# A change to a kernel

A Trainium2 kernel in raw Bass. Each change is traced through the code before it is run; then its result is given, and at the end why.

## The inputs

From the reference program:

~~~python
D_MODEL = 1024
BATCH = 1
SEQ = 256
DEPTH = 2
N_MEM = 256
D_FF = 2816
EPS = 1e-6
GLA_HEADS = 4
GLA_DK = D_MODEL // 2 // GLA_HEADS
GLA_DV = D_MODEL // GLA_HEADS
GLA_GATE_RANK = 16
GLA_GATE_TAU = 16.0
GLA_CHUNK = 64
MLA_HEADS = 8
MLA_Q_RANK = 384
MLA_KV_RANK = 256
MLA_NOPE = 128
MLA_ROPE = 64
MLA_DV = 128
ROPE_BASE = 10000.0
Q_BLOCK = 128
MEM_HEADS = 4
MEM_DH = 128
MEM_Q_WIDTH = MEM_HEADS * MEM_DH
MIX_WIDTH = D_MODEL + MEM_Q_WIDTH
GLA_WIDTHS = (GLA_HEADS * GLA_DK, GLA_HEADS * GLA_DK, GLA_HEADS * GLA_DV,
              GLA_GATE_RANK, GLA_HEADS * GLA_DV, MEM_Q_WIDTH)
GLA_IN = sum(GLA_WIDTHS)
GLA_SPLITS = tuple(int(c) for c in np.cumsum(GLA_WIDTHS)[:-1])
MLA_WIDTHS = (MLA_Q_RANK, MLA_KV_RANK, MLA_ROPE, MEM_Q_WIDTH)
MLA_IN = sum(MLA_WIDTHS)
MLA_SPLITS = tuple(int(c) for c in np.cumsum(MLA_WIDTHS)[:-1])
N_GLA = (DEPTH + 1) // 2
N_MLA = DEPTH // 2
DEPTH_2 = 1
D_MIX = D_MODEL
D_LRU = D_MIX // 2
LRU_HEADS = 8
CONV_WIDTH = 4
LRU_C = 8.0
def setup_inputs(seed=0):
    out = dict(first_inputs(seed))
    for name, value in second_inputs(seed + 1).items():
        if name != "x":
            out[name + "_2"] = value
    return out
def setup_inputs(seed=0):
    import zlib
    import numpy as np
    out = dict(_drawn_inputs(seed))
    spreads = {}
    factors = {'ffn1_norm': 3.083,
     'ffn2_norm': 3.936,
     'mem_norm': 7.709,
     'memq_norm': 8.0,
     'memk_norm': 8.0,
     'gla_out_norm': 4.093,
     'mla_q_norm': 8.0,
     'mla_kv_norm': 8.0,
     'mla_qn_norm': 8.0,
     'mla_qr_norm': 8.0,
     'mla_kn_norm': 8.0,
     'mla_kr_norm': 8.0,
     'norm1_g_2': 4.01,
     'conv_b_2': 3.542,
     'lru_ba_f_2': 29.041,
     'lru_bx_f_2': 27.014,
     'lru_ba_b_2': 33.028,
     'lru_bx_b_2': 21.443,
     'norm2_g_2': 4.974,
     'normf_g_2': 22.856}
    for name, (base, spread) in spreads.items():
        noise = np.random.default_rng([zlib.crc32(name.encode()), seed]).standard_normal(out[name].shape)
        drawn = base * np.exp(spread * noise) if base else spread * noise
        out[name] = __import__('jax').numpy.asarray(drawn.astype(out[name].dtype))
    for name, factor in factors.items():
        out[name] = (out[name] * factor).astype(out[name].dtype)
    return out
~~~

## The kernel

This version passes the check below. Parts that the changes do not touch are left out, as marked.

~~~python
from contextlib import ExitStack
import concourse.bass as bass
from concourse import mybir
import numpy as np
ALU = mybir.AluOpType
ACT = mybir.ActivationFunctionType
AX = mybir.AxisListType
F32 = mybir.dt.float32
F32R = mybir.dt.float32r
BF16 = mybir.dt.bfloat16
I32 = mybir.dt.int32
P = 128
D = 1024
KD = D // P
T = 256
TT = T // P
# ... lines 17 to 19 left out
CW = 256
# ... lines 21 to 28 left out
MEMW = EH * EDH
CAT = (D + MEMW) // P
DL = 512
CT = DL // P
CONV = 4
LRU_C = 8.0
# ... lines 35 to 41 stand in the diff
MIX_SLOTS = 4
NEG = -1.0e30
VROW = {}
def _pack(names):
    at = 0
    for name, n in names:
# ... lines 48 to 54 left out
C_ID, C_ONES, C_BLK, C_ROT, C_CAUSAL, C_GMASK, C_IOTA, C_PIDX, C_EPS, C_MEAN, C_SEL, C_PART = 0, 128, 256, 384, 512, 640, 768, 800, 801, 802, 930, 947
NCONST = 979
NFOUR = 256 + 2 * T
def constants():
# ... lines 59 to 73 left out
    c[:, C_IOTA:C_IOTA + CAP] = 1.0 + np.arange(CAP)
    c[:, C_PIDX] = 1.0 + i % CAP
    c[:, C_EPS] = EPS
    c[:, C_MEAN:C_MEAN + P] = 1.0 / D
    c[:, C_SEL:C_SEL + NE + 1] = (i % CAP)[:, None] == np.arange(NE + 1)[None, :]
    c[:, C_PART + NE] = 1.0 / D
# ... lines 80 to 94 left out
def program(nc, A, out):
    ctx = ExitStack()
    with ctx:
        def sem(name):
            return ctx.enter_context(nc.semaphore(name))
# ... lines 100 to 103 left out
        bulk, bulk_at = place("bulk", 10 * SLOT + ARENA)
# ... lines 105 to 123 left out
        ident, ones = cst[:, C_ID:C_ID + P], cst[:, C_ONES:C_ONES + P]
        blk, rotm = cst[:, C_BLK:C_BLK + P], cst[:, C_ROT:C_ROT + P]
        causal, gmask = cst[:, C_CAUSAL:C_CAUSAL + P], cst[:, C_GMASK:C_GMASK + P].bitcast(I32)
# ... lines 127 to 130 left out
        small = words(256)
        rrow = words(T)
# ... lines 133 to 154 left out
        def bank(b):
            return ps[:, b, :]
# ... lines 157 to 210 left out
        tile_done = sem("tile_done")
        act_out = sem("act_out")
        dve_out = sem("dve_out")
# ... lines 214 to 265 left out
        l_ic = sem("l_ic")
        late_loaded = [sem("late_loaded0"), sem("late_loaded1")]
        four_low = sem("four_low")
        odd_zero = sem("odd_zero")
        four_fold = sem("four_fold")
        lru_full = sem("lru_full")
# ... lines 272 to 277 stand in the diff
        r_aff = sem("r_aff")
        onehot_ready = sem("onehot_ready")
        gx_done = sem("gx_done")
        gx_half = sem("gx_half")
        xe_half = sem("xe_half")
        moe_ready = [sem(f"moe_ready{i}") for i in range(WIDES)]
# ... lines 284 to 302 left out
        def plan(name, bnk, eng):
            count[eng] += 1
            where[name] = (len(order), bnk, eng, count[eng])
            order.append(name)
        def done(name):
            return where[name][0] + 1
        def out_of(name):
            _, _, eng, n = where[name]
            return (act_out if eng == "act" else dve_out), n
        def tbank(name):
            return bank(where[name][1])
# ... lines 314 to 368 left out
        for i, nm in enumerate(["ncq", "nckv", "nkr"]):
# ... lines 370 to 422 left out
            plan(nm, g % 8, "dve")
            g += 1
        for i in range(CT):
            plan(f"fb{i}", i, "act")
        plan("lo", 0, "dve")
# ... lines 428 to 437 stand in the diff
            b = where[name][1]
            prev[name] = seen.get(b)
            seen[b] = name
        WOUT = ((4, 5, 0, 1, 2, 3), (4, 5, 0, 1, 2, 3))
        WOUT2 = (2, 3, 0, 1)
# ... lines 443 to 455 left out
        slot_no = {k: n for n, k in enumerate(mix_slots)}
        def mix_slot_free(eng, n):
# ... lines 458 to 479 left out
            eng.wait_ge(tile_done, done(task))
# ... lines 481 to 524 left out
        def mix_hi_part(key):
            kind, i = hi_home[split_no[key]]
            return ffnbuf if kind == "ffn" else slot(i) if kind == "ring" else view(i, SLOT)
        def view(off, n):
            assert off + n <= ARENA
            return arena[:, off:off + n]
        def flat(ap):
            return ap.rearrange("p a b -> p (a b)")
        def v3(off, a, b):
            return view(off, a * b).rearrange("p (a b) -> p a b", a=a)
        xT_lo = v3(6160, KD, T)
        hid_lo = view(8208, 4 * CW).rearrange("p (b j t) -> p b j t", b=2, j=2)
        PAR = (0, 0, 1, 1)
        def w_hi(f, b, i):
            return view((9232, 0)[1 - b if f == 3 else b] + i * SLOT, SLOT)
# ... lines 540 to 552 left out
        al_T = view(17408, T)
        alow_w = view(17664, KD * GRANK).rearrange("p (k c) -> p k c", k=KD)
        alow_hi = view(18048, KD * GRANK).rearrange("p (k c) -> p k c", k=KD)
        alpha_w = view(8208, GH * GDK)
# ... lines 557 to 562 left out
        gout = view(17792, GDV)
        resetm = memT.rearrange("p k t -> p (k t)")[:, 0:GH * T]
        cq, ckv, krt = v3(9216, 3, T), v3(9984, 2, T), view(10496, T)
        qn_T, qr_T = v3(10752, MH, T), v3(12800, MH // 2, T)
        kn_T = v3(13824, MH, T)
        rope_t = view(17424, 2 * T)
# ... lines 569 to 572 left out
        ul = view(8208, CT * 260).rearrange("p (c t) -> p c t", c=CT)
# ... lines 574 to 578 left out
        fc = view(14368, NFOUR)
        lw = view(16252, 16 * P).rearrange("p (m c n) -> p m c n", m=4, c=CT)
        ehid, ehT = [flat(xT)[:, i * HALF:(i + 1) * HALF] for i in (2, 3)]
        esilu = ehid
        eout = flat(xT)[:, 0:2 * HALF].rearrange("p (h n) -> p h n", h=2)
        E0 = 8 * SLOT
        aff = v3(E0, TT, NE)
        slot_rows = v3(E0 + 32, TT, NE + 1)
        S1 = v3(E0 + 72, TT, CAP)
        sge = v3(E0 + 136, TT, P)
        pe_T = v3(E0 + 392, TT, P)
        work = view(E0 + 136, T)
# ... lines 591 to 596 stand in the diff
        sel, mean_part = cst[:, C_SEL:C_SEL + NE + 1], cst[:, C_PART:C_PART + CAP]
        gain2 = small[:, 240:240 + KD]
        mhalf = small[:, 248:248 + TT]
        mem_rows = slot(8).rearrange("p (t d) -> p t d", t=TT)
        block = ctx.enter_context(nc.Block())
        def after(eng, used, f, c):
# ... lines 603 to 617 left out
        def _(sp):
            def w8(w, c0, n):
                return w.rearrange("(k p) n -> p k n", p=P)[:, :, c0:c0 + n]
            def gu_loads(f, c, b):
# ... lines 622 to 626 left out
                for i, w in enumerate((wg, wu)):
                    src = w.rearrange("(k p) n -> p k n", p=P)[:, :, bass.ds(c * CW, CW)]
                    landing = gate0_loaded if isinstance(c, int) and f == c == i == 0 else gu_ready[b]
                    sp.dma_start(slot(3 * b + i).rearrange("p (k n) -> p k n", k=KD), src).then_inc(landing, 16)
            def dn_load(f, c, b):
# ... lines 632 to 635 left out
                src = wd.rearrange("(j p) n -> p j n", p=P)[:, bass.ds(c * 2, 2), :]
                sp.dma_start(slot(3 * b + 2).rearrange("p (j n) -> p j n", j=2), src).then_inc(dn_ready[b], 16)
# ... lines 638 to 665 left out
            def mix_loads(n0, n1):
                for n in range(n0, n1):
# ... lines 668 to 674 left out
                    if what.startswith("memkv"):
                        dst, src = s.rearrange("p (k n) -> p k n", k=KD), w8(A["mem_w_kv"][int(what[-1])], i * CW, CW)
                    elif what == "gla":
                        dst, src = s.rearrange("p (k n) -> p k n", k=KD), w8(A["gla_w_in"][0], i, CW)
                    elif what == "mla":
                        dst, src = s.rearrange("p (k n) -> p k n", k=KD)[:, :, 0:i[1]], w8(A["mla_w_in"][0], i[0], i[1])
# ... lines 681 to 683 left out
                    elif what == "uq":
# ... lines 685 to 688 left out
                        for dst, c, width in parts[:-1]:
                            src = w8(A["mla_w_uq"][0], i * 384 + c, width)
                            sp.dma_start(dst, src).then_inc(mix_ready[n % MIX_SLOTS], 16)
                        dst, c, width = parts[-1]
                        src = w8(A["mla_w_uq"][0], i * 384 + c, width)
                    elif what == "ukv":
                        dst = s.rearrange("p (k n) -> p k n", k=2)
                        src = w8(A["mla_w_ukv"][0], i * D, D)
                    elif what == "win2":
                        dst, src = s.rearrange("p (k n) -> p k n", k=KD), w8(A["w_in_2"], i * CW, CW)
                    elif what == "wout2":
                        dst = s.rearrange("p (j n) -> p j n", j=2)
                        src = A["w_out_2"].rearrange("(c j p) n -> c p j n", p=P, j=2)[i]
                    else:
                        dst = s.rearrange("p (j n) -> p j n", j=2)
                        src = A["w_out"][int(what[-1])].rearrange("(c j p) n -> c p j n", p=P, j=2)[i]
                    sp.dma_start(dst, src).then_inc(mix_ready[n % MIX_SLOTS], 16)
            def expert_load(e, i, n):
                w = A[("w_gate_2", "w_up_2", "w_down_2")[i // 4]]
                w = w[bass.ds(e, 1)].rearrange("a k n -> (a k) n") if not isinstance(e, int) else w[e]
                if i < 8:
                    src = w.rearrange("(p k) n -> p (k n)", p=P)[:, (i % 4) * 2 * SLOT:(i % 4 + 1) * 2 * SLOT]
                else:
                    src = w.rearrange("(j p b) n -> j p (b n)", j=NJ, p=P)[i - 8]
                sp.dma_start(wide(wide_of(n)), src).then_inc(moe_ready[wide_of(n)], 16)
            sp.dma_start(ident, A["const"][:, C_ID:C_ID + P]).then_inc(ident_loaded, 16)
# ... lines 715 to 730 left out
            for i in range(12):
                if i in (0, 1):
                    sp.wait_ge(tile_done, done(f"fo{2 * i + 1}"))
                if i == 2:
                    sp.wait_ge(dn_used, NFFN * NCH)
                    sp.wait_ge(tile_done, done("li13"))
                    sp.dma_start(normf, A["normf_g_2"].partition_broadcast(P)).then_inc(normf_loaded, 16)
                    mix_loads(NMLA + 7, NMLA + 8)
                    sp.wait_ge(tile_done, done("lg3"))
                if i == 3:
                    sp.wait_ge(tile_done, done("fa3"))
                    sp.wait_ge(l_ic, 2)
                if i == 4:
                    sp.wait_ge(tile_done, done("fb3"))
# ... lines 745 to 831 left out
        def _(pe):
            def begin(name):
                if prev[name] is not None:
                    pe.wait_ge(*out_of(prev[name]))
            def end(ins):
                ins.then_inc(tile_done, 1)
# ... lines 838 to 842 left out
            def zero_y():
                for b in range(4, 8):
                    pe.matmul(bank(b), zero_bf[0:1, 0:P], zero_bf[0:1, :], start=True, stop=False,
                              skip_group_check=True)
            def ffn(f):
# ... lines 848 to 853 left out
                def gate_up_first(b):
                    if f:
                        pe.wait_ge(gu_split, NCH * f * 2 + 2)
                    for k in range(KD if f else 0):
                        if k % 2 == 0:
                            fed(n, k // 2)
                        for j in range(2):
                            for i in range(2):
                                y = ps[:, 2 * b + j, i * T:(i + 1) * T]
                                for m, (w_, x_) in enumerate(terms(b, i, j, k)):
                                    ins = pe.matmul(y, w_, x_, start=(k == i == m == 0), stop=(k == KD - 1 and m == 2),
                                                    skip_group_check=True)
                    for m, i in () if f else ((0, 0), (1, 0), (0, 1), (1, 1), (2, 0), (2, 1)):
# ... lines 867 to 872 left out
                        for k in range(KD):
# ... lines 874 to 879 left out
                            for j in range(2):
                                w_, x_ = terms(b, i, j, k)[m]
# ... lines 882 to 884 left out
                    if f:
                        mean_square(n, bank(4)).then_inc(rsum_done, 1)
# ... lines 887 to 915 left out
                def first_mean():
                    pe.wait_ge(const_loaded, 16)
                    mean_square(0, bank(4)).then_inc(rsum_done, 1)
# ... lines 919 to 1003 left out
            def head_values(kind, values, h):
# ... lines 1005 to 1007 left out
                for mt in range(TT):
                    q0 = P if causal_ and mt else 0
                    ins = pe.matmul(tbank(f"{tag}.pv{h}")[:, q0:T], values[:, mt, h * P:(h + 1) * P],
                                    pT[:, h % 2, mt * T + q0:(mt + 1) * T], start=(mt == 0), stop=(mt == 1),
                                    skip_group_check=True)
# ... lines 1013 to 1260 left out
            for k in range(KD):
                if k % 2 == 0:
                    fed(6, k // 2)
                for i in range(CT):
# ... lines 1265 to 1269 left out
                    if k == KD - 1:
                        end(ins)
            end(mean_square(6, tbank("R6")))
            def gate_or_four(w, i):
                wt = weights(("win2", (2 if w == "lg" else 4) + i // 2))
                begin(f"{w}{i}")
                end(turned_split(f"{w}{i}", wt, (i % 2) * P, XNT))
# ... lines 1277 to 1279 left out
            for dr in range(2):
                for j, w in enumerate("ri"):
                    for i in range(CT):
                        begin(f"l{w}{dr}{i}")
                        pe.wait_ge(conv_done, i + 1)
                        end(pe.matmul(tbank(f"l{w}{dr}{i}")[:, 0:T], lw[:, 2 * dr + j, i, :], conv[:, i, :],
# ... lines 1286 to 1290 left out
            for i in range(CT):
                begin(f"fa{i}")
                even_, odd_ = tbank(f"fa{i}")[:, 0:P], tbank(f"fa{i}")[:, P:2 * P]
                pe.matmul(even_, four[:, i, 0:P], fc[:, 0:P], start=True, stop=True, skip_group_check=True)
                pe.matmul(odd_, fodd[:, i, :], fc[:, P:2 * P], start=False, stop=False, skip_group_check=True)
                end(pe.matmul(odd_[0:1, :], four[:, i, P:P + 1], fc[:, 0:P], start=False, stop=True, skip_group_check=True))
            for i in range(CT):
                begin(f"fb{i}")
# ... lines 1299 to 1302 left out
                end(ins)
            project_out()
            pe.wait_ge(rwg_done, 1)
            def logits(b):
                pe.wait_ge(x_ready, 4 * 7 + b + 1)
                for k in (2 * b, 2 * b + 1):
                    g = k % 4 * CAP
                    pe.matmul(tbank("lo")[g:g + CAP, 0:T], rw[:, k, :], xT[:, k, :], start=(k < 4), stop=False,
                              skip_group_check=True)
            def mean_squares(b):
                pe.wait_ge(nsq_done, 4 * 7 + b + 1)
                for k in (2 * b, 2 * b + 1):
                    g = k % 4 * CAP
                    ins = pe.matmul(tbank("lo")[g:g + CAP, 0:T], mean_part, sq[:, k * T:(k + 1) * T], start=False,
                                    stop=(k >= 4), skip_group_check=True)
                return ins
            def rows_back(t, h):
                begin(f"xr{2 * t + h}")
                for k in range(4):
                    ins = pe.matmul(tbank(f"xr{2 * t + h}")[:, k * P:(k + 1) * P], xT[:, 4 * h + k, t * P:(t + 1) * P],
                                    ident, start=(k == 0), stop=False, skip_group_check=True)
                end(ins)
            def keep_warm(n):
                for _ in range(n):
                    pe.matmul(bank(0)[:, 0:P], ident, ident, start=True, stop=True)
            begin("lo")
            logits(0)
            logits(1)
            mean_squares(0)
            mean_squares(1)
            logits(2)
            mean_squares(2)
            logits(3)
            end(mean_squares(3))
            begin("ls")
            pe.wait_ge(*out_of("lo"))
            for t in range(TT):
                ins = pe.matmul(tbank("ls")[:, t * (NE + 1):(t + 1) * (NE + 1)], parts[:, t * P:(t + 1) * P], sel,
                                start=(t == 0), stop=True, skip_group_check=True)
# ... lines 1342 to 1370 stand in the diff
                    for t in range(TT):
                        b = bank(2) if first and k >= 2 else bank(1)
                        ins = pe.matmul(b[:, T + k * CAP:T + (k + 1) * CAP], xn[:, t, k * P:(k + 1) * P], S1[:, t, :],
                                        start=(t == 0 and k in (0, 2 if first else 0)), stop=(t == TT - 1),
                                        skip_group_check=True)
                    if first and k == 1:
# ... lines 1377 to 1379 left out
            def combine(e, h, tiles=range(TT)):
                pe.wait_ge((eo_act, eo_dve)[h], e + 1)
                for t in tiles:
                    ins = pe.matmul(ybank[:, t, h, :], pe_T[:, t, :], eout[:, h, :], start=False, stop=False,
                                    skip_group_check=True)
                    ins.then_inc(y_done if h == 0 or t == 0 else cmb_done, 1)
            def expert(e, n0, q, first=False, third=False):
                def landed_wide(i):
                    n = n0 + i
                    pe.wait_ge(moe_ready[wide_of(n)], 16 * load_turn(n) + (36 // RING * 16 * q if q is not None else 0))
                    return wide(wide_of(n))
                if first:
                    gather(e)
                if q is not None:
                    pe.wait_ge(xe_ready, e + 1)
                for i in range(8):
                    half = i // 4
                    if i == 0 and q is None:
                        pe.wait_ge(xe_half, 1)
                    if i == 1 and q is None:
                        gather(0, range(4, KD), first=True)
                        pe.wait_ge(xe_ready, 1)
                    if i == 0 and q is not None:
                        pe.wait_ge(hT_ready, e)
                    if i == 4 and q is not None:
                        pe.wait_ge(peT_ready, e)
                    w = landed_wide(i).rearrange("p (k n) -> p k n", k=2)
                    for kk in range(2):
                        k = 2 * (i % 4) + kk
                        for j in range(NJ):
# ... lines 1410 to 1415 stand in the diff
                                       ehid.rearrange("p (q b) -> p b q", b=4)[:, b, :], ident)
                ins.then_inc(tr_done, 1)
                pe.wait_ge(sge_ready, e + 1)
                for t in range(TT):
                    ins = pe.transpose(bank(1)[:, t * P:(t + 1) * P], sge[:, t, :], ident)
                ins.then_inc(tr_done, 1)
                if q is not None:
                    pe.wait_ge(eo_act, e)
                    pe.wait_ge(eo_dve, e)
                if third:
                    for _ in range(3):
                        pe.matmul(bank(2), ident, xn[:, 0, 0:HALF], start=True, stop=True)
                elif q is not None:
                    gather(e + 1)
                pe.wait_ge(hT_ready, e + 1)
                for i in range(8, 12):
                    j = i - 8
                    w = landed_wide(i).rearrange("p (c n) -> p c n", c=4)
                    for h in range(2):
                        for c in range(4):
                            ins = pe.matmul(ps[c * CAP:(c + 1) * CAP, 2 + h, :],
                                            ehT[:, c * P + j * CAP:c * P + (j + 1) * CAP],
# ... lines 1438 to 1445 left out
                    if third and i < 11:
                        for _ in range(2 if i == 8 else 1):
                            pe.matmul(bank(0), ident, xn[:, 0, 0:HALF], start=True, stop=True)
# ... lines 1449 to 1458 left out
        def _(act):
# ... lines 1460 to 1473 left out
            def squares(b):
                act.activation(sq[:, b * 2 * T:(b + 1) * 2 * T], flat(xT[:, 2 * b:2 * b + 2, :]),
                               ACT.Square).then_inc(nsq_done, 1)
            def root(of):
                act.activation(rrow, of, ACT.Sqrt, bias=epsc).then_inc(r_root, 1)
# ... lines 1479 to 1510 left out
            def ffn(f):
# ... lines 1512 to 1515 left out
                if f == 0:
# ... lines 1517 to 1519 left out
                    for t in range(TT):
                        act.activation(memT[:, 4 * t:4 * t + 4, :], mem_rows[:, t, :], ACT.Square,
                                       accum_out=small[:, 18 + t:19 + t]).then_inc(mem_ssq, 1)
                act.wait_ge(rsum_done, f + 1)
                root(bank(4)[:, 0:T])
                if f == 0:
                    act.wait_ge(mem_ssq, 2)
                    act.activation(small[:, 18:20], small[:, 18:20], ACT.Sqrt, bias=epsc, scale=1.0 / D).then_inc(mem_ssq, 1)
# ... lines 1528 to 1550 left out
            def evac(name, dst, src=None, func=ACT.Copy, **kw):
                if where[name][2] != "act":
                    return
                act.wait_ge(tile_done, done(name))
                src = tbank(name)[:, 0:T] if src is None else src
                act.activation(dst, src, func, **kw).then_inc(act_out, 1)
            def mem_kv(L, n):
                for h in range(EH):
# ... lines 1559 to 1561 left out
                    if h == 2:
                        act.wait_ge(tile_done, done(f"R{n}"))
# ... lines 1564 to 1569 left out
            def piece_squares(name):
                i = piece_no[name]
                _, sq, _, vals, _, _ = pieces[i]
                if i >= 2:
                    act.wait_ge(tile_done, done(pieces[i - 2][0]))
# ... lines 1575 to 1608 left out
            def head_copy(kind, h):
                tag, n, causal_, _, at, before = kind
                act.wait_ge(tile_done, done(f"{tag}.tr{h}"))
# ... lines 1612 to 1668 left out
            act.activation(small[:, 20:28], lam8, ACT.Exp, scale=-1.0).then_inc(lam_exp, 1)
# ... lines 1670 to 1699 left out
            def gla_squares():
                for t in range(TT):
                    for h in range(GH):
# ... lines 1703 to 1705 left out
                        act.activation(gt1[:, h, :], o_rows[:, t, h * GDV:(h + 1) * GDV], ACT.Square,
                                       accum_out=small[:, 32 + 4 * t + h:33 + 4 * t + h]).then_inc(go_ssq, 1)
            def gla_root():
                act.wait_ge(go_ssq, TT * GH)
                act.activation(small[:, 32:40], small[:, 32:40], ACT.Sqrt, bias=epsc, scale=1.0 / GDV).then_inc(go_ssq, 1)
# ... lines 1711 to 1810 left out
            act.dma_start(rw[:, :, 0:NE], A["w_router_2"].rearrange("(k p) e -> p k e", p=P)).then_inc(router_loaded, 16)
# ... lines 1812 to 1855 left out
            for t in range(TT):
                ins = act.activation(aff[:, t, :], aff[:, t, :], ACT.Exp, scale=rcol[:, t:t + 1],
                                     accum_out=small[:, 42 + t:43 + t])
# ... lines 1859 to 1863 left out
            def expert(e, first):
                act.wait_ge(moe_used, 12 * e + 4)
                act.activation(esilu, bank(0), ACT.Silu).then_inc(es_done, 1)
                act.wait_ge(tr_done, 2 * e + 1)
                act.activation(ehT, bank(0), ACT.Copy).then_inc(hT_ready, 1)
# ... lines 1869 to 1871 left out
                act.activation(eout[:, 0, :], bank(2), ACT.Copy).then_inc(eo_act, 1)
# ... lines 1873 to 1876 left out
            for n, (h, t) in enumerate((h, t) for h in range(2) for t in range(TT)):
                act.wait_ge(*((cmb_done, NE) if h and t else (y_done, 3 * NE - 2 + n)))
                act.activation(xn[:, t, h * HALF:(h + 1) * HALF], ybank[:, t, h, :], ACT.Square,
                               accum_out=small[:, 16 + 2 * h + t:17 + 2 * h + t]).then_inc(ssq_done, 1)
                if h:
# ... lines 1882 to 1884 left out
                    act.activation(ssq, ssq, ACT.Sqrt, bias=small[:, 16 + t:17 + t], scale=1.0 / D).then_inc(root_done, 1)
            for t in range(TT):
                act.wait_ge(z_done, t + 1)
                act.wait_ge(r_done, NFFN + 3 + t)
                act.activation(xn[:, t, 0:HALF], xn[:, t, 0:HALF], ACT.Copy, scale=small[:, 18 + t:19 + t]).then_inc(out_act, 1)
        @block.vector
        def _(dve):
# ... lines 1892 to 1903 left out
            def take(n, b, factor):
# ... lines 1905 to 1908 left out
                else:
                    dve.wait_ge(*y_waits(n)[b])
                    dve.scalar_tensor_tensor(out=xs_, in0=y_, scalar=factor, in1=xs_, op0=ALU.mult,
                                             op1=ALU.add).then_inc(x_ready, 1)
# ... lines 1913 to 1921 left out
            def normed(n):
                inverse(n).then_inc(dve_out, 1)
                dve.wait_ge(*out_of(f"R{n}"))
                for b in range(4):
                    dve.tensor_tensor(xs[:, 2 * b:2 * b + 2, :], xT[:, 2 * b:2 * b + 2, :],
                                      rrow.unsqueeze(1).broadcast_to([P, 2, T]), ALU.mult).then_inc(xs_done, 1)
# ... lines 1928 to 2016 left out
            def evac(name, dst, src=None):
                if where[name][2] != "dve":
                    return
                dve.wait_ge(tile_done, done(name))
                dve.tensor_copy(dst, tbank(name)[:, 0:T] if src is None else src).then_inc(dve_out, 1)
# ... lines 2022 to 2041 left out
            def head_max(kind, i):
                tag, n, causal_, cat0, at, before = kind
                bk = tbank(f"{tag}.sc{i}")
                dve.wait_ge(tile_done, done(f"{tag}.sc{i}"))
# ... lines 2046 to 2097 left out
            for h in range(GH):
                name = f"la{h}"
                if where[name][2] == "dve":
                    dve.wait_ge(tile_done, done(name))
                    dve.tensor_scalar(gt1[:, h, :], tbank(name)[:, 0:T], vcol("gla_b", h), None,
                                      ALU.add).then_inc(dve_out, 1)
# ... lines 2104 to 2127 left out
            dve.tensor_tensor(flat(ke), flat(k_T), flat(ke), ALU.mult).then_inc(g_feat, 1)
            dve.wait_ge(g_exp, 4)
            dve.tensor_tensor(flat(kdec), flat(k_T), flat(kdec), ALU.mult).then_inc(g_feat, 1)
# ... lines 2131 to 2145 left out
            for t in range(TT):
                dve.wait_ge(tile_done, done(f"gs{t}"))
                dve.copy_predicated(s_T[:, t], gmask.unsqueeze(1).broadcast_to([P, GH, P]),
                                    tbank(f"gs{t}").rearrange("p (h c) -> p h c", h=GH)).then_inc(dve_out, 1)
            def states(n):
                for hp in range(2):
                    name = f"u{n}{hp}"
                    dve.wait_ge(tile_done, done(name))
# ... lines 2154 to 2163 left out
                    ins.then_inc(dve_out, 1)
# ... lines 2165 to 2219 left out
            def squares(name):
# ... lines 2221 to 2224 left out
                dve.wait_ge(tile_done, done(pieces[i - 2][0]))
# ... lines 2226 to 2243 left out
            def turn_k():
                dve.wait_ge(rope_loaded, 16)
                dve.wait_ge(tile_done, done("rkr"))
                dve.tensor_tensor(tmp[:, 0, 0:T], tbank("rkr")[:, 0:T], sin, ALU.mult).then_inc(dve_out, 1)
                link(dve.tensor_tensor(krt, krt, cos, ALU.mult))
                dve.wait_ge(*out_of("rkr"))
                dve.tensor_tensor(krt, krt, tmp[:, 0, 0:T], ALU.add).then_inc(rope_done, 1)
            def turn_q(p):
# ... lines 2252 to 2254 left out
                dve.wait_ge(tile_done, done(f"rq{p}"))
                dve.tensor_tensor(tp, tbank(f"rq{p}").rearrange("p (h t) -> p h t", h=2),
                                  sin.unsqueeze(1).broadcast_to([P, 2, T]), ALU.mult).then_inc(dve_out, 1)
                link(dve.tensor_tensor(q2, q2, cos.unsqueeze(1).broadcast_to([P, 2, T]), ALU.mult))
                dve.wait_ge(*out_of(f"rq{p}"))
                dve.tensor_tensor(q2, q2, tp, ALU.add).then_inc(rope_done, 1)
# ... lines 2261 to 2319 left out
            def scaled(name, dst):
                dve.wait_ge(tile_done, done(name))
                dve.tensor_tensor(dst, tbank(name)[:, 0:T], rrow, ALU.mult).then_inc(dve_out, 1)
# ... lines 2323 to 2338 left out
            def one_minus_square(dr):
# ... lines 2340 to 2342 left out
                dve.scalar_tensor_tensor(out=flat(b_), in0=flat(b_), scalar=1.0, in1=flat(r_), op0=ALU.add,
                                         op1=ALU.mult).then_inc(l_m2, 1)
            def recurrence(dr):
# ... lines 2346 to 2348 left out
                link(dve.tensor_tensor(flat(b_), flat(b_), flat(i_), ALU.mult))
                if dr:
                    four_lows(2, 4)
                for i in range(CT):
# ... lines 2353 to 2357 left out
                    ins = dve.tensor_tensor_scan(o, a1, b1, 0.0, ALU.mult, ALU.add)
                link(ins)
            def fold():
# ... lines 2361 to 2365 left out
                dve.tensor_tensor(first, first, mirrored, ALU.add).then_inc(four_fold, 1)
# ... lines 2367 to 2369 left out
            dve.reciprocal(rrow, rrow).then_inc(r_done, 1)
# ... lines 2371 to 2394 left out
            link(dve.tensor_tensor(flat(hf), flat(hf), flat(hb), ALU.add))
# ... lines 2396 to 2398 left out
                dve.tensor_tensor(hf[:, k, :], hf[:, k, :], gel[:, k, :], ALU.mult).then_inc(lru_full, 1)
            for h in range(2):
                k = slice(2 * h, 2 * h + 2)
                dve.wait_ge(lru_high, h + 1)
                dve.tensor_tensor(hi(mixT)[:, k, :], hf[:, k, :], as32(mixH)[:, k, :], ALU.subtract).then_inc(lru_out, 1)
# ... lines 2404 to 2409 stand in the diff
            both = tbank("ls")[:, 0:TT * (NE + 1)].rearrange("p (t e) -> p t e", t=TT)
            dve.wait_ge(tile_done, done("ls"))
            dve.tensor_scalar(rcol.unsqueeze(2), both[:, :, NE:NE + 1], EPS, None, ALU.add).then_inc(r_eps, 1)
            dve.tensor_reduce(small[:, 40:42], both[:, :, 0:NE], AX.X, ALU.max, negate=True).then_inc(dve_out, 1)
            dve.wait_ge(*out_of("ls"))
            dve.tensor_tensor(aff, both[:, :, 0:NE], small[:, 40:42].unsqueeze(2).broadcast_to([P, TT, NE]),
                              ALU.add).then_inc(r_max, 1)
            dve.wait_ge(r_exp, 1)
# ... lines 2418 to 2427 stand in the diff
                    ins.then_inc(dve_out, 1)
                    dve.wait_ge(*out_of("aft"))
                elif r < CAP // 8 - 1:
# ... lines 2431 to 2443 stand in the diff
                                  gain2.unsqueeze(2).broadcast_to([P, KD, CAP]), ALU.mult).then_inc(xe_ready, 1)
            def onehot(e):
                dve.tensor_tensor(S1, slot_rows[:, :, bass.ds(e, 1)].broadcast_to([P, TT, CAP]),
                                  iota.unsqueeze(1).broadcast_to([P, TT, CAP]), ALU.is_equal).then_inc(onehot_ready, 1)
            def expert(e, before=True, ahead=False, own=False):
                if own:
# ... lines 2450 to 2454 left out
                dve.tensor_tensor(ehid, esilu, bank(1), ALU.mult).then_inc(eh_done, 1)
# ... lines 2456 to 2458 left out
                    dve.wait_ge(tr_done, 2 * e + 2)
                if before:
                    dve.wait_ge(cmb_done, e)
                dve.tensor_copy(flat(pe_T), bank(1)[:, 0:TT * P]).then_inc(peT_ready, 1)
                if ahead:
# ... lines 2464 to 2479 stand in the diff
                    expert(3 * q + 1 + r, ahead=(r < 2), own=(r == 0))
            dve.wait_ge(normf_loaded, 16)
            for t in range(TT):
                dve.wait_ge(ssq_done, t + 1)
                dve.tensor_scalar(small[:, 16 + t:17 + t], small[:, 16 + t:17 + t], 1.0 / D, EPS, ALU.mult,
                                  ALU.add).then_inc(bias_done, 1)
                dve.tensor_tensor(xn[:, t, 0:HALF], ybank[:, t, 0, :], normf[:, 0:HALF], ALU.mult).then_inc(z_done, 1)
            for t in range(TT):
                root = small[:, 18 + t:19 + t]
# ... lines 2489 to 2494 left out
        def _(pool):
# ... lines 2496 to 2509 left out
            def norm_sum(n):
                for b in range(1, 4):
                    pool.wait_ge(nsq_done, 4 * n + b + 1)
                    pool_link(pool.tensor_tensor(sq[:, 0:2 * T], sq[:, 0:2 * T], sq[:, 2 * b * T:2 * (b + 1) * T], ALU.add))
                pool.tensor_tensor(sq[:, 0:T], sq[:, 0:T], sq[:, T:2 * T], ALU.add).then_inc(sum_done, 1)
# ... lines 2515 to 2529 left out
            pool.wait_ge(tile_done, done("mv0.11"))
# ... lines 2531 to 2554 left out
            for m, name in enumerate(("lru_wa_f_2", "lru_wx_f_2", "lru_wa_b_2", "lru_wx_b_2")):
                for h in range(2):
                    src = A[name].rearrange("(c h) i j -> h i c j", h=2)[h]
                    pool.dma_start(lw[64 * h:64 * (h + 1), m, :, 64 * h:64 * (h + 1)], src).then_inc(lw_loaded, 16)
# ... lines 2559 to 2564 left out
            for dr in range(2):
                i_ = lru_bufs(dr)[1]
                pool.wait_ge(*out_of(f"li{dr}3"))
                pool.tensor_tensor(flat(i_), flat(i_), flat(conv), ALU.mult).then_inc(l_ic, 1)
# ... lines 2569 to 2614 left out
    host.update(const=constants(), rope=rope_constants(), four=fourier_constants(), vecs=vectors(host))
# ... lines 2616 to 2624 left out
~~~

## The check

Each version is built for the chip and then run in the instruction-level simulator with its race detector on. The run must end, and the outputs must be finite and agree with the reference within bounds. A version can fail by a data race, a semaphore race, a deadlock, NaN or inf, wrong values, a read of memory that it has not written, or a refusal by the build. The simulator fills memory that was never written with NaN and refuses most reads of bytes that still belong to an earlier tile. The race detector takes semaphore waits and drains, with what follows from them, as order. Queue order serves between TensorE's matmuls and transposes, except in the row-tile case below; on another engine it does not order a compute instruction's write after an earlier compute instruction's read, whatever the distance. It also counts as data races, when nothing orders them, two engines on one PSUM bank and 32-partition quadrant, reads included; two matmuls from different row tiles of one tiling mode into one bank and quadrant; and two Pool instructions in which different Q7 cores both read or both write the same 16 partitions, the cores being counted from each operand's start partition. A wait on an engine's compute instruction covers its earlier compute instructions. Most reads of SBUF or PSUM bytes last written under another tensor's name are refused, padding included.

## Change 1, to the kernel above

~~~diff
--- before.py
+++ after.py
@@ -35,7 +35,7 @@
 NE, CAP, FE = 16, 32, 2048
 WIDES = 11
 RING = 9
-WARM = (8, 2, 3)
+WARM = 3
 NJ = P // CAP
 SLOT = 2048
 FFN_SLOTS = 6
@@ -272,6 +272,8 @@
         lru_high = sem("lru_high")
         lru_out = sem("lru_out")
         tri_ready = sem("tri_ready")
+        low_ready = sem("low_ready")
+        rank_part = sem("rank_part")
         r_work = sem("r_work")
         r_max = sem("r_max")
         r_exp = sem("r_exp")
@@ -428,10 +430,11 @@
         plan("ls", 3, "dve")
         plan("xr0", 4, "act")
         plan("xr1", 5, "act")
+        plan("s0", 3, "dve")
         plan("aft", 1, "dve")
         plan("xr2", 6, "act")
         plan("xr3", 7, "act")
-        plan("slt", 2, "dve")
+        plan("slt", 3, "dve")
         plan("cum", 3, "dve")
         prev, seen = {}, {}
         for name in order:
@@ -591,6 +594,7 @@
         parts = view(E0 + 136, T)
         mask = v3(E0 + 520, TT, NE)
         tri = view(E0 + 392, P)
+        low_mask = rrow[:, 0:P]
         normf = view(E0 + 648, D)
         xe = v3(E0 + 648 + D, KD, CAP)
         rw = cst[:, C_BLK:C_BLK + 2 * P].rearrange("p (k e) -> p k e", k=KD)
@@ -1342,29 +1346,34 @@
             end(ins)
             rows_back(0, 0)
             rows_back(0, 1)
+            begin("s0")
             pe.wait_ge(r_aff, 1)
+            for t in range(TT):
+                ins = pe.transpose(tbank("s0")[:, t * P:(t + 1) * P], aff[:, t, 0:1].broadcast_to([P, P]), ident)
+            end(ins)
             for t in range(TT):
                 ins = pe.transpose(tbank("aft")[0:NE, t * P:(t + 1) * P], aff[:, t, :], ident)
             end(ins)
             rows_back(1, 0)
             rows_back(1, 1)
-            keep_warm(WARM[0])
-            pe.wait_ge(r_work, 1)
-            for t in range(TT):
-                ins = pe.transpose(tbank("slt")[:, t * NE:(t + 1) * NE], work[0:NE, t * P:(t + 1) * P],
-                                   ident[0:NE, 0:NE])
-            end(ins)
-            keep_warm(WARM[1])
-            begin("cum")
-            pe.wait_ge(tri_ready, 1)
-            pe.wait_ge(*out_of("slt"))
-            for i, (t, m, of) in enumerate(((0, tri, 0), (1, ones, 0), (1, tri, 1))):
-                ins = pe.matmul(tbank("cum")[:, t * NE:(t + 1) * NE], m, mask[:, of, :], start=(i == 0), stop=(i != 1),
-                                skip_group_check=True)
-            end(ins)
-            keep_warm(WARM[2])
+            keep_warm(WARM)
             for i in range(4):
                 pe.wait_ge(*out_of(f"xr{i}"))
+            def chosen():
+                begin("slt")
+                pe.wait_ge(r_work, 1)
+                for t in range(TT):
+                    ins = pe.transpose(tbank("slt")[:, t * NE:(t + 1) * NE], work[0:NE, t * P:(t + 1) * P],
+                                       ident[0:NE, 0:NE])
+                end(ins)
+            def counted():
+                begin("cum")
+                pe.wait_ge(tri_ready, 1)
+                pe.wait_ge(*out_of("slt"))
+                for i, (t, m, of) in enumerate(((0, tri, 0), (1, ones, 0), (1, tri, 1))):
+                    ins = pe.matmul(tbank("cum")[:, t * NE:(t + 1) * NE], m, mask[:, of, :], start=(i == 0), stop=(i != 1),
+                                    skip_group_check=True)
+                end(ins)
             def gather(e, pieces=range(KD), first=False):
                 pe.wait_ge(onehot_ready, e + 1)
                 for k in pieces:
@@ -1410,6 +1419,8 @@
                             ins = pe.matmul(ps[j * CAP:(j + 1) * CAP, half, :], xe[:, k, :],
                                             w[:, kk, j * HALF:(j + 1) * HALF], start=(k == 0), stop=(k == KD - 1))
                     ins.then_inc(moe_used, 1)
+                    if q is None and i in (1, 2):
+                        (chosen, counted)[i - 1]()
                 pe.wait_ge(eh_done, e + 1)
                 for b in range(4):
                     ins = pe.transpose(bank(0)[:, b * P:(b + 1) * P],
@@ -2404,6 +2415,7 @@
             dve.wait_ge(mix_split, split_no[("wout2", WOUT2[2])] + 1)
             split_mix(("wout2", WOUT2[3]))
             dve.tensor_scalar(tri, causal, -1.0, None, ALU.is_lt).then_inc(tri_ready, 1)
+            dve.tensor_scalar(low_mask, causal, -1.0, None, ALU.is_ge).then_inc(low_ready, 1)
             for b in range(4):
                 take(7, b, 1.0)
             evac("lo", parts)
@@ -2418,10 +2430,30 @@
             link(dve.reciprocal(small[:, 44:46], small[:, 42:44]))
             dve.tensor_tensor(aff, aff, small[:, 44:46].unsqueeze(2).broadcast_to([P, TT, NE]),
                               ALU.mult).then_inc(r_aff, 1)
-            m8 = small[0:NE, 48:56]
-            w_, src = work[0:NE, :], tbank("aft")[0:NE, 0:T]
-            dve.wait_ge(tile_done, done("aft"))
-            for r in range(CAP // 8):
+            def first_places():
+                s0, junk = tbank("s0")[:, 0:T], flat(xe)
+                dve.wait_ge(low_ready, 1)
+                dve.wait_ge(tile_done, done("s0"))
+                for t in range(TT):
+                    own, same = aff[:, t, 0:1], small[:, 48 + t:49 + t]
+                    dve.scalar_tensor_tensor(out=junk[:, t * P:(t + 1) * P], in0=s0[:, t * P:(t + 1) * P], scalar=own, in1=low_mask,
+                                             op0=ALU.is_equal, op1=ALU.mult, accum_out=same).then_inc(rank_part, 1)
+                dve.wait_ge(rank_part, 1)
+                dve.tensor_scalar(junk, s0, aff[:, 0, 0:1], small[:, 48:49], ALU.is_gt, ALU.add,
+                                  accum_out=slot_rows[:, 0, 0:1]).then_inc(rank_part, 1)
+                dve.wait_ge(rank_part, 2)
+                dve.tensor_scalar(junk[:, 0:P], s0[:, 0:P], aff[:, 1, 0:1], small[:, 49:50], ALU.is_ge, ALU.add,
+                                  accum_out=small[:, 50:51]).then_inc(rank_part, 1)
+                dve.wait_ge(rank_part, 4)
+                dve.tensor_scalar(junk[:, P:T], s0[:, P:T], aff[:, 1, 0:1], small[:, 50:51], ALU.is_gt, ALU.add,
+                                  accum_out=slot_rows[:, 1, 0:1]).then_inc(dve_out, 1)
+            m8 = small[0:NE, 56:64]
+            def best(r):
+                w_, src = work[0:NE, :], tbank("aft")[0:NE, 0:T]
+                if r == 0:
+                    dve.wait_ge(tile_done, done("aft"))
+                else:
+                    src = w_
                 link(dve.max(m8, src))
                 ins = dve.match_replace(w_, m8, src, -1.0)
                 if r == 0:
@@ -2431,13 +2463,13 @@
                     link(ins)
                 else:
                     ins.then_inc(r_work, 1)
-                src = w_
-            dve.wait_ge(tile_done, done("slt"))
-            dve.tensor_scalar(flat(mask), tbank("slt")[:, 0:TT * NE], -1.0, None, ALU.is_equal).then_inc(dve_out, 1)
-            dve.wait_ge(*out_of("slt"))
-            dve.wait_ge(tile_done, done("cum"))
-            dve.scalar_tensor_tensor(out=slot_rows[:, :, 0:NE], in0=tbank("cum")[:, 0:TT * NE].rearrange("p (t e) -> p t e", t=TT),
-                                     scalar=1.0, in1=mask, op0=ALU.add, op1=ALU.mult).then_inc(dve_out, 1)
+            def places():
+                dve.wait_ge(tile_done, done("slt"))
+                dve.tensor_scalar(flat(mask), tbank("slt")[:, 0:TT * NE], -1.0, None, ALU.is_equal).then_inc(dve_out, 1)
+                dve.wait_ge(*out_of("slt"))
+                dve.wait_ge(tile_done, done("cum"))
+                dve.scalar_tensor_tensor(out=slot_rows[:, :, 0:NE], in0=tbank("cum")[:, 0:TT * NE].rearrange("p (t e) -> p t e", t=TT),
+                                         scalar=1.0, in1=mask, op0=ALU.add, op1=ALU.mult).then_inc(dve_out, 1)
             def tokens(e):
                 dve.wait_ge(gx_done, e + 1)
                 dve.tensor_tensor(xe, bank(1)[:, T:2 * T].rearrange("p (k s) -> p k s", k=KD),
@@ -2464,16 +2496,22 @@
                     tokens(e + 1)
                 dve.wait_ge(moe_used, 12 * e + 12)
                 dve.tensor_copy(eout[:, 1, :], bank(3)).then_inc(eo_dve, 1)
-            dve.wait_ge(*out_of("cum"))
+            first_places()
+            dve.wait_ge(*out_of("s0"))
             onehot(0)
+            best(0)
             dve.wait_ge(gain2_loaded, 16)
             dve.wait_ge(gx_half, 1)
             dve.tensor_tensor(xe[:, 0:2, :], bank(1)[:, T:T + 2 * CAP].rearrange("p (k s) -> p k s", s=CAP),
                               gain2[:, 0:2].unsqueeze(2).broadcast_to([P, 2, CAP]), ALU.mult).then_inc(xe_half, 1)
+            for r in range(1, CAP // 8):
+                best(r)
             dve.wait_ge(gx_done, 1)
             dve.tensor_tensor(xe[:, 2:KD, :], bank(2)[:, T + 2 * CAP:2 * T].rearrange("p (k s) -> p k s", s=CAP),
                               gain2[:, 2:KD].unsqueeze(2).broadcast_to([P, KD - 2, CAP]),
                               ALU.mult).then_inc(xe_ready, 1)
+            places()
+            dve.wait_ge(*out_of("cum"))
             expert(0, before=False)
             with dve.Fori(0, 5) as q:
                 for r in range(3):
~~~

### Trace

1. The hunks, in order.
   - `WARM` becomes the integer 3.
   - New semaphores `low_ready` and `rank_part`.
   - Plan: `s0` (bank 3, dve) goes between `xr1` and `aft`; `slt` moves from bank 2 to bank 3.
   - `low_mask = rrow[:, 0:P]`.
   - PE: `s0` transposes are added; the selection and count parts become `chosen()` and `counted()`, with `keep_warm(3)` left before the `xr` waits.
   - PE expert 0: `chosen` runs after i == 1, `counted` after i == 2.
   - DVE: `low_mask` is written after `tri`; `first_places`, `best(r)` and `places` replace straight-line code, and `m8` moves to `small` 56:64.
   - DVE order becomes first_places, onehot(0), best(0), `xe[:, 0:2, :]`, best(1..3), rest of xe, places, expert(0).

2. Plan numbering. The PE ends tiles in the order lo, ls, xr0, xr1, s0, aft, xr2, xr3, slt, cum, and the printed plan has the same order, so `tile_done` targets match. The dve tiles are lo, ls, s0, aft, slt, cum. The DVE increments `dve_out` at the evacuation of lo, the negated max (ls), the last op of `first_places` (s0), the match_replace of `best(0)` (aft), the mask (slt) and the final slot rows (cum). The counts agree.

3. Bank 3. Successive users are ls, s0, slt, cum. `begin("s0")` waits for `ls` evacuation, the `negate=True` reduce. The subtract that also reads `both` precedes `r_max`, then `r_exp`, then `r_aff`; the PE waits `r_aff` 1 before writing `s0`, so that read closes too. `chosen` waits for `s0`, and `counted` for `slt`. Bank 3 is next written by the down matmuls at i = 8, after `eh_done` 1, which the DVE issues in `expert(0)` after waiting out `cum`. Bank 3 is ordered.

4. `low_mask`. It is [P, 128] fp32 in the row buffer `rrow`, written by the DVE and read by the DVE after `low_ready` 1. The last printed norm use of `rrow` lies before the mixer's second half; whether unseen code touches it later cannot be told. The 0/1 product with the equality gives a tie count, so values look right in shape.

5. `first_places`. `rank_part` goes 1, 2 from the two equality ops, 3 and 4 from the next two. The t = 0 total reads `small` 48 after count 1; the t = 1 parts read column 49 after count 2 and column 50 after count 4. Scalars are therefore complete when read. `junk` is `flat(xe)`, KD*CAP = 256 elements, enough for T = 256. One detail: the first `tensor_scalar` writes all of `junk` after waiting only for count 1, while the t = 1 equality op wrote `junk[:, P:T]`. That is write after write on one engine's queue, with no read of `junk`; the statement of the check names write-after-read as the unordered case, so this one is not counted as decisive.

6. Semaphore `onehot_ready`. Question: does anything that used to hold before `onehot(0)` no longer hold? In the old order the DVE waited `out_of("cum")` before `onehot(0)`. Reaching `cum` implied `slt`, `r_work`, and all four rounds of max and match_replace, hence the end of all reads of `aft` in bank 1. The new order waits only `out_of("s0")`, issues `onehot(0)`, and only then issues `best(0)`.

7. What `best(0)` touches. `src = tbank("aft")[0:NE, 0:T]`, with `plan("aft", 1, "dve")`: bank 1, partitions 0 to 15, columns 0:256. Both `dve.max(m8, src)` and `dve.match_replace(w_, m8, src, -1.0)` read it. Its only wait on another engine is `tile_done` for `aft`.

8. What the PE does on `onehot_ready` 1. `gather` begins with `pe.wait_ge(onehot_ready, e + 1)`; for k = 0 and 1 the output bank is `bank(1)`, since `first and k >= 2` is false. The write is `b[:, T + k*CAP : T + (k+1)*CAP]`, that is columns 256:288 and 288:320 on all 128 partitions, quadrant 0 included. `start` is set at k = 0, t = 0.

9. Is there an order between the two? Before the gather the PE has waited for the four `xr` evacuations, which are planned on `act`, and for `onehot_ready` 1. The latter is the instruction ahead of `best(0)`, so it covers nothing in `best(0)`. Nothing printed makes the PE wait `out_of("aft")` there; `r_work` is waited in `chosen()`, after the gather and after i == 1. In the other direction, the DVE waits `gx_half` 1 only after `best(0)`. `tile_done` of `aft` orders the transposes before the read, not the gather after it. The call that gathers pieces 0 to 3 is in left-out lines, but `xe_half` must come from `gx_half`, which the PE needs before it runs i == 0, so this gather is issued before `chosen`.

10. Does the column gap help? The DVE reads columns 0:256 and the PE writes 256:320 of one 2 KiB bank. The Trainium skill's PSUM page says collisions go by bank and 32-partition quadrant, not by address, so disjoint columns do not separate them. Partitions 0 to 15 sit in quadrant 0, which the gather writes. The pair is unordered.

11. The remaining places. The second half of the gather uses bank 2, which `slt` has left. Matmuls i = 0 to 3 write bank 0 and i = 4 to 7 write bank 1; i = 4 on the PE comes after `counted`, which waits `slt` evacuation and hence all `best` rounds, so that pair is closed. `places` overwrites column 0 of `slot_rows` after `onehot(0)` read it, with the cum waits between. `sge` shares `E0 + 136` with `work`; the writer of `sge` lies in left-out lines, so no claim is made.

12. No cycle appears: `best(1..3)` need no later PE work, `chosen` follows `r_work`, and `places` follows `counted`. The build meets ordinary operands. The ranked fault is the bank-1 overlap of steps 6 to 10: the PE's first gather against the DVE's reads of `aft`. The forecast is a data race reported as a PSUM bank conflict.

Verdict before the run: it fails with a data race (chance of passing: 7 in 100).

### Result

The version failed with a data race.

~~~text
RaceCondition: Single-core race (core 0)
WRITE(bulk) without proper synchronization with prior op WRITE(bulk) which is DVE instruction #836, but this WRITE is only synchronized with DVE instructions through #835.
Prior Instruction I-10541 : DVE TensorScalarPtr out=[dt.float32@bulk_set+38664:[[38808, 128], [1, 128]], dt.float32@keep_set+13465:[[13928, 128], [1, 1]]] in=[dt.float32@ps_set+1664:[[4096, 128], [1, 128]], dt.float32@bulk_set+36880:[[38808, 128], [1, 1]], dt.float32@keep_set+13672:[[13928, 128], [1, 128]]] op0=AluOpType.is_equal reverse0=False op1=AluOpType.mult reverse1=False apply_transpose=False is_tensor_scalar_addr=False is_scalar_tensor_tensor=True is_tensor_tensor_scan=False negate_second_output=False  update:S[rank_part]++1
Current Instruction I-10543 : DVE TensorScalarPtr wait:S[rank_part]>=1 out=[dt.float32@bulk_set+38536:[[38808, 128], [1, 256]], dt.float32@bulk_set+36896:[[38808, 128], [1, 1]]] in=[dt.float32@ps_set+1536:[[4096, 128], [1, 256]], dt.float32@bulk_set+36864:[[38808, 128], [1, 1]], dt.float32@keep_set+13464:[[13928, 128], [1, 1]]] op0=AluOpType.is_gt reverse0=False op1=AluOpType.add reverse1=False apply_transpose=False is_tensor_scalar_addr=False is_scalar_tensor_tensor=False is_tensor_tensor_scan=False negate_second_output=False  update:S[rank_part]++1
~~~

## Trying a fix

The message sets two DVE writes in `bulk` against each other. Prior I-10541, instruction #836, is the t = 1 equality and writes 128 columns of `junk` from 38664. Current I-10543 is the t = 0 total; it writes 256 columns from 38536, thus over 38664, and waits only `rank_part` 1, the t = 0 equality. Step 5 dismissed this wrongly: the new `rank_part` 1 wait set it off. It must be 2. The next total overwrites `junk[:, 0:P]` after waiting 2, so it needs 3. Separately, steps 6 to 10 hold: `onehot(0)` releases a bank-1 gather while `best(0)` reads `aft` there. Putting `best(0)` first closes that through the existing semaphore, and three rounds still follow the write of `xe[:, 0:2, :]`.

~~~diff
--- before.py
+++ after.py
@@ -2439,8 +2439,8 @@
                     dve.scalar_tensor_tensor(out=junk[:, t * P:(t + 1) * P], in0=s0[:, t * P:(t + 1) * P], scalar=own, in1=low_mask,
                                              op0=ALU.is_equal, op1=ALU.mult, accum_out=same).then_inc(rank_part, 1)
-                dve.wait_ge(rank_part, 1)
+                dve.wait_ge(rank_part, 2)
                 dve.tensor_scalar(junk, s0, aff[:, 0, 0:1], small[:, 48:49], ALU.is_gt, ALU.add,
                                   accum_out=slot_rows[:, 0, 0:1]).then_inc(rank_part, 1)
-                dve.wait_ge(rank_part, 2)
+                dve.wait_ge(rank_part, 3)
                 dve.tensor_scalar(junk[:, 0:P], s0[:, 0:P], aff[:, 1, 0:1], small[:, 49:50], ALU.is_ge, ALU.add,
                                   accum_out=small[:, 50:51]).then_inc(rank_part, 1)
@@ -2499,6 +2499,6 @@
             first_places()
             dve.wait_ge(*out_of("s0"))
+            best(0)
             onehot(0)
-            best(0)
             dve.wait_ge(gain2_loaded, 16)
             dve.wait_ge(gx_half, 1)
~~~

Each total now waits for every earlier write of the `junk` columns it replaces: counts 2, 3 and the existing 4, all reached by earlier DVE instructions. `best(0)` needs only `aft`, which the PE transposes before any gather, so no cycle arises. Its final wait precedes `onehot(0)`, hence the bank-1 gather. The remaining risk is a left-out writer of `sge` that takes `onehot_ready` as leave to overwrite `work`, or a left-out use of `rrow`. Chance of passing: 72 in 100.

The patched version failed with a data race.

~~~text
RaceCondition: Single-core race (core 0)
READ(bulk) without proper synchronization with prior op WRITE(bulk) which is Pool instruction #119, but this READ is only synchronized with Pool instructions through #118.
Prior Instruction I-10885 :  PL TensorTensor wait:S[onehot_ready]>=1 out=[dt.float32@bulk_set+37000:[[38808, 128], [1, 128]]] in=[dt.float32@bulk_set+36936:[[38808, 128], [0, 4], [1, 32]], dt.float32@bulk_set+36864:[[38808, 128], [0, 4], [0, 32]]] op=AluOpType.mult 
Current Instruction I-10558 : DVE Max out=[dt.float32@keep_set+13472:[[13928, 16], [1, 8]]] in=[dt.float32@bulk_set+37000:[[38808, 16], [1, 256]]]  update:S[dve_chain]++1
~~~

### A second try, on top of the first

The first fault is gone: both `rank_part` waits held, and another fault that it hid now shows. Pool I-10885, released by `onehot_ready` 1, multiplies S1 by the first `aff` column. It writes 128 columns at 37000, which is 36864 + 136, the place of `sge`. DVE I-10558 is a `max` over 256 columns at 37000, which is `work`, read in rounds 1 to 3. Formerly `onehot(0)` followed `cum`, so `work` was dead; the change's early `onehot(0)` ends that, and the PE transposes in `chosen()` are exposed too. Holding `onehot(0)` back would undo the aim, so `work` needs other storage. The arena is full by its offsets, but `rrow` has T columns, and its `low_mask` is last read in `first_places`, which the `s0` wait covers.

~~~diff
--- before.py
+++ after.py
@@ -591,5 +591,5 @@
         sge = v3(E0 + 136, TT, P)
         pe_T = v3(E0 + 392, TT, P)
-        work = view(E0 + 136, T)
+        work = rrow
         parts = view(E0 + 136, T)
         mask = v3(E0 + 520, TT, NE)
~~~

With `work` in `rrow`, Pool may write `sge` while rounds 1 to 3 and `chosen()` use the scores. `best(0)` writes all T columns on 16 partitions after both reads of `low_mask`, so no unwritten byte is read, and no space is added. The PE reads the final scores after `r_work`. What remains open is a left-out use of `rrow` at that time, the values of the accumulated places, and left-out readers that relied on the late `onehot_ready`. Chance of passing: 80 in 100.

The patched version passed the check.

The pass confirms that the patched lines remove both reported races; the patched version was not run on a chip. The `rank_part` counts add order between writes that nobody reads, while moving `work` cures a real clobber of the scores. Putting `best(0)` first gives up its overlap with the first gather. No run tested that hunk alone, so the bank-1 fault is not proven by a run.

## Why change 1 failed

The checker does not take DVE queue order as ordering a write after an earlier write: a wait or a drain, directly or through others, has to order each earlier op on the same bytes before the write. The first message shows that. Before the change these ops did not exist.

Bytes shared by two views need the last use of one ordered before the first write of the other. The old wait for `out_of("cum")` before `onehot(0)` gave `work` that order.

On a chip this pair should harm nothing (not run): the code never reads `junk`, each result goes out through `accum_out`, and `xe` is rewritten only after `out_of("s0")`. Only the checker objects to it.

The trace in hindsight. The verdict was right, but the forecast named the wrong race: it ranked bank 1 first. Step 5 found the exact pair and then dropped it: "names write-after-read as the unordered case, so this one is not counted as decisive". False: the checker reports this write after write. Step 5 also missed that the count-3 write of all of `junk` meets the write of `junk[:, 0:P]` after `wait_ge(rank_part, 2)`.

Step 11 saw that `sge` shares `E0 + 136` with `work` and made no claim, since the writer is left out. The second run showed that writer: Pool, released by `onehot_ready` 1. Step 6 had asked what the old position of `onehot(0)` guaranteed, but followed it to bank 1 alone.

Step 12's "`places` follows `counted`" is true only of its last op: `counted` waits `out_of("slt")`, the mask that `places` writes first. There is still no cycle, since that mask needs only `slt`, which `chosen` ends earlier.

The bank-1 doubt is not settled by a run. From the code it looks real, the gather waiting only on `onehot_ready`; step 9 leaned on a left-out gather call. The patched version does not have it, since `best(0)` ends before `onehot(0)`.

To carry over. When several ops outside TensorE's queue share one scratch output, even one that nobody reads, check that a semaphore wait or a drain, directly or through others, orders each pair of overlapping writes, since the race detector counts unordered writes as well as reads. When a signal moves earlier, check everything that it releases on every engine, views that share bytes included.
